# A change to a kernel

A Trainium2 kernel in raw Bass. Each change is traced through the code before it is run; then its result is given, and at the end why.

## The inputs

From the reference program:

~~~python
D_MODEL = 1024
BATCH = 1
SEQ = 256
DEPTH = 2
N_MIXERS = 3
BLOCK = 128
RMS_EPS = 1e-6
SWA_HEADS = 16
SWA_KV_HEADS = 2
SWA_HEAD_DIM = 64
SWA_WINDOW = 128
REL_BUCKETS = 32
REL_MAX_DIST = 128
SB_HEADS = 16
SB_HEAD_DIM = 64
MLA_HEADS = 16
MLA_NOPE_DIM = 64
MLA_ROPE_DIM = 32
MLA_V_DIM = 64
MLA_Q_RANK = 384
MLA_KV_RANK = 256
ROPE_THETA = 10000.0
FFN_DIM = 2816
N_EXPERTS = 8
TOP_K = 2
EXPERT_DIM = 3584
kernel_name = 'hybrid_swa_stickbreak_mla_moe_trunk'
_drawn_inputs = setup_inputs
def setup_inputs(seed: int = 0) -> dict:
    key = jax.random.key(seed)
    ks = jax.random.split(key, 24)
    f32 = jnp.float32
    nA, nB, nC = _n_layers_of(0), _n_layers_of(1), _n_layers_of(2)
    n_dense, n_moe = len(range(0, DEPTH, 2)), len(range(1, DEPTH, 2))
    def w(k, shape, fan_in):
        return jax.random.normal(k, shape, f32) * (fan_in ** -0.5)
    def gain(k, shape):
        return 1.0 + 0.02 * jax.random.normal(k, shape, f32)
    qkv_a = (SWA_HEADS + 2 * SWA_KV_HEADS) * SWA_HEAD_DIM
    mla_down = MLA_Q_RANK + MLA_KV_RANK + MLA_ROPE_DIM
    return {
        'x': jax.random.normal(ks[0], (BATCH, SEQ, D_MODEL), f32),
        'rel_bias': 0.5 * jax.random.normal(ks[1], (REL_BUCKETS, SWA_HEADS), f32),
        'attn_norm': gain(ks[2], (DEPTH, D_MODEL)),
        'ffn_norm': gain(ks[3], (DEPTH, D_MODEL)),
        'final_norm': gain(ks[4], (D_MODEL,)),
        'swa_w_qkv': w(ks[5], (nA, D_MODEL, qkv_a), D_MODEL),
        'swa_b_qkv': 0.02 * jax.random.normal(ks[6], (nA, qkv_a), f32),
        'swa_sinks': 0.5 * jax.random.normal(ks[7], (nA, SWA_HEADS), f32),
        'swa_w_o': w(ks[8], (nA, SWA_HEADS * SWA_HEAD_DIM, D_MODEL), SWA_HEADS * SWA_HEAD_DIM),
        'sb_w_qkv': w(ks[9], (nB, D_MODEL, 3 * SB_HEADS * SB_HEAD_DIM), D_MODEL),
        'sb_w_o': w(ks[10], (nB, SB_HEADS * SB_HEAD_DIM, D_MODEL), SB_HEADS * SB_HEAD_DIM),
        'mla_w_down': w(ks[11], (nC, D_MODEL, mla_down), D_MODEL),
        'mla_q_norm': gain(ks[12], (nC, MLA_Q_RANK)),
        'mla_w_uq': w(ks[13], (nC, MLA_Q_RANK, MLA_HEADS * (MLA_NOPE_DIM + MLA_ROPE_DIM)), MLA_Q_RANK),
        'mla_kv_norm': gain(ks[14], (nC, MLA_KV_RANK)),
        'mla_w_ukv': w(ks[15], (nC, MLA_KV_RANK, MLA_HEADS * (MLA_NOPE_DIM + MLA_V_DIM)), MLA_KV_RANK),
        'mla_w_o': w(ks[16], (nC, MLA_HEADS * MLA_V_DIM, D_MODEL), MLA_HEADS * MLA_V_DIM),
        'ffn_w_gate': w(ks[17], (n_dense, D_MODEL, FFN_DIM), D_MODEL),
        'ffn_w_up': w(ks[18], (n_dense, D_MODEL, FFN_DIM), D_MODEL),
        'ffn_w_down': w(ks[19], (n_dense, FFN_DIM, D_MODEL), FFN_DIM),
        'moe_router': w(ks[20], (n_moe, D_MODEL, N_EXPERTS), D_MODEL),
        'moe_w_gate': w(ks[21], (n_moe, N_EXPERTS, D_MODEL, EXPERT_DIM), D_MODEL),
        'moe_w_up': w(ks[22], (n_moe, N_EXPERTS, D_MODEL, EXPERT_DIM), D_MODEL),
        'moe_w_down': w(ks[23], (n_moe, N_EXPERTS, EXPERT_DIM, D_MODEL), EXPERT_DIM),
    }
def setup_inputs(seed=0):
    import zlib
    import numpy as np
    out = dict(_drawn_inputs(seed))
    spreads = {}
    factors = {'final_norm': 2.872, 'swa_sinks': 5.349}
    for name, (base, spread) in spreads.items():
        noise = np.random.default_rng([zlib.crc32(name.encode()), seed]).standard_normal(out[name].shape)
        drawn = base * np.exp(spread * noise) if base else spread * noise
        out[name] = __import__('jax').numpy.asarray(drawn.astype(out[name].dtype))
    for name, factor in factors.items():
        out[name] = (out[name] * factor).astype(out[name].dtype)
    return out
~~~

## The kernel

This version passes the check below. Parts that the changes do not touch are left out, as marked.

~~~python
from contextlib import ExitStack
import numpy as np
import concourse.bass as bass
from concourse import mybir
F32 = mybir.dt.float32
F32R = mybir.dt.float32r
I32 = mybir.dt.int32
U32 = mybir.dt.uint32
ALU = mybir.AluOpType
ACT = mybir.ActivationFunctionType
AX = mybir.AxisListType
P = 128
SEQ, D = 256, 1024
TB = SEQ // P
DT = D // P
HALF = 512
DH = D // HALF
# ... lines 18 to 21 left out
GROUP = 4
# ... lines 23 to 25 left out
E, EDIM = 8, 3584
BT = HALF // P
QUAD = 32
GROUPS = P // QUAD
CHUNKS = 3
CAP = CHUNKS * QUAD
SPAN = EDIM // GROUPS
# ... lines 33 to 35 left out
SPAN_TILES = SPAN // P
OUT = D // GROUPS
SLOTS = 8
SLOT = EDIM
LOADS = 2 * DT + 2 * GROUPS
LANDED = (16, 32, 48)
LIGHT = (1, 7)
LIGHT_CHUNKS = 2
LIGHT_CAP = LIGHT_CHUNKS * QUAD
HEAVY_BEFORE = E - len(LIGHT)
RANKS = [LIGHT.index(n) + HEAVY_BEFORE if n in LIGHT else n - sum(m < n for m in LIGHT) for n in range(E)]
PASSES = 1 + -(-(SEQ - LIGHT_CAP) // LIGHT_CAP)
assert LIGHT[-1] == E - 1
def chunks(i):
    return CHUNKS if isinstance(i, int) and i % E not in LIGHT else LIGHT_CHUNKS
def ahead_of(i, heavy, light):
    if isinstance(i, int):
        return sum(light if e in LIGHT else heavy for e in range(i))
# ... lines 54 to 61 stand in the diff
SOFT_TOP = 30.0
LATE = 3
NORMS = [("attn_norm", 0), ("ffn_norm", 0), ("attn_norm", 1), ("ffn_norm", 1), ("final_norm", None)]
NORM_ORDER = [(tb, dh) for dh in range(DH) for tb in range(TB)]
HALF_T = DT // 2
# ... lines 67 to 114 left out
C_IDENT, C_TRI, C_BEFORE, C_FLIP, C_IOTA = 0, P, 2 * P, 3 * P, 4 * P
C_DESC = C_IOTA + SEQ
C_TOKEN = C_DESC + E
C_SLOT = C_TOKEN + 3 * TB
# ... lines 119 to 132 left out
    for tb in range(TB):
# ... lines 134 to 155 left out
        self.at, self.fills, self.frees, self.next = {}, [0] * 8, [0] * 8, 0
    def use(self, key, bank=None, counted=True):
        if bank is None:
            bank = self.next
            self.next = (bank + 1) % 8
        self.at[key] = (bank, self.fills[bank], self.frees[bank])
        self.fills[bank] += 1
        self.frees[bank] += counted
LAST = H // GROUP - 1
def plan():
# ... lines 166 to 182 left out
        for t, bank in enumerate(banks):
# ... lines 184 to 194 left out
    for tb, bank in enumerate((4, 5)):
        u.use(("wo0", 0, tb), bank)
    u.use(("oT0", 1), 6)
    for tb, bank in enumerate((2, 7)):
# ... lines 199 to 204 left out
        for j, bank in enumerate(banks):
# ... lines 206 to 217 left out
    for tb in range(TB):
# ... lines 219 to 223 left out
    for j, bank in ((2, 6), (3, 2)):
# ... lines 225 to 234 left out
        for tb in range(TB):
# ... lines 236 to 239 left out
        for tb in range(TB):
            u.use(("wo1", dh, tb), (4, 5, 0, 1)[2 * dh + tb])
    transposed("xT", (2, 3, 6, 7))
    u.use("quad logits", 4)
    u.use("logits", 5)
    u.use("places", 0)
# ... lines 246 to 257 stand in the diff
    frees = [b - a for a, b in zip(frees, u.frees)]
    return u.at, fills, frees
USES, FILLS, FREES = plan()
SKIPPED = [(kind, b) for kind in ("g", "u") for b in range(2 * LIGHT_CHUNKS, 2 * CHUNKS)] + [("y", 1)]
# ... lines 262 to 268 stand in the diff
    def __init__(self, engine, sem):
        self.engine, self.sem, self.n, self.i, self.each = engine, sem, 0, None, 0
    def mark(self, instruction):
        instruction.then_inc(self.sem, 1)
# ... lines 273 to 275 left out
    def loop(self, i, first, each):
        self.i, self.each = i, each
        self.n -= first * each
# ... lines 279 to 283 left out
def build(nc, a):
    ctx = ExitStack()
    with ctx:
        def sb(name, shape, dt=F32):
            return ctx.enter_context(nc.sbuf_tensor(name, shape, dt))
        def sem(name):
            return ctx.enter_context(nc.semaphore(name))
# ... lines 291 to 332 left out
        item_expert = sb("item_expert", [P, E], I32)
        pcol = sb("pcol", [P, TB, 1])
        top = sb("top", [P, TB, E])
        top_at = sb("top_at", [P, TB, E], U32)
        token = sb("token", [P, TB, 3])
        next_slots = sb("next_slots", [P, 3])
# ... lines 339 to 346 stand in the diff
        split_size = 2 * SPLIT * unit_size
        input_size = 2 * DT * SEQ
        with nc.sbuf_tensor("split_area", [P, split_size + input_size + 6 * HALF], F32R) as split_area:
            pass
# ... lines 351 to 367 left out
        before = consts[:, C_BEFORE:C_BEFORE + P]
        flip = consts[:, C_FLIP:C_FLIP + P]
        iota = consts[:, C_IOTA:C_IOTA + SEQ]
# ... lines 371 to 414 left out
        act_up = work[:, 0:CHUNKS * SPAN].rearrange("p (c f) -> p c f", c=CHUNKS)
        w0 = CHUNKS * SPAN
        place = work[:, w0:w0 + TB * CAP].rearrange("p (t s) -> p t s", t=TB)
        w0 += TB * CAP
        x_gained = [work[:, w0 + n * HALF:w0 + (n + 1) * HALF] for n in range(TB)]
        w0 = (SLOTS // 2) * SLOT
        gathered = late_area[:, w0:w0 + DT * CAP].rearrange("p (t s) -> p t s", t=DT)
        w0 = split_size + input_size
        hidden_turned = late_area[:, w0:w0 + CHUNKS * SPAN].rearrange("p (c f) -> p c f", c=CHUNKS)
        y_sb = qT[:, 0:CHUNKS, 0:OUT]
        h_rows = kv_area[:, 0:CHUNKS * OUT].rearrange("p (c n) -> p c n", c=CHUNKS)
        quad_logits = kv_area[:, D:D + SEQ]
        place_back = kv_area[:, D:D + CHUNKS * SEQ].rearrange("p (c s) -> p c s", c=CHUNKS)
        slot_rows = consts[:, C_SLOT:C_SLOT + CHUNKS]
        minus_slot_rows = consts[:, C_SLOT + CHUNKS:C_SLOT + 2 * CHUNKS]
# ... lines 430 to 440 stand in the diff
        hidden_ready = sem("hidden_ready")
        next_rows_ready = sem("next_rows_ready")
        gathered_ready = sem("gathered_ready")
        x_added = sem("x_added")
        place_back_ready = sem("place_back_ready")
# ... lines 446 to 452 left out
        psum_full = [sem(f"psum_full{n}") for n in range(8)]
        psum_free = [sem(f"psum_free{n}") for n in range(8)]
# ... lines 455 to 501 left out
        items_ready = sem("items_ready")
        order_ready = sem("order_ready")
        place_ready = sem("place_ready")
# ... lines 505 to 514 stand in the diff
        stored = sem("stored")
        def begin(pe, key, i=None):
            b, _, n = USES[key]
            if looped(key):
                pe.wait_ge(psum_free[b], ahead_of(i, FREES[b], LIGHT_FREES[b]) + n)
            elif n > 0:
                pe.wait_ge(psum_free[b], n)
            return bank[:, b, :]
        def filled(ins, key):
            ins.then_inc(psum_full[USES[key][0]], 1)
        def full(eng, key, i=None):
            b, n, _ = USES[key]
            eng.wait_ge(psum_full[b], ahead_of(i, FILLS[b], LIGHT_FILLS[b]) + (n + 1) if looped(key) else n + 1)
            return bank[:, b, :]
        def freed(ins, key):
            ins.then_inc(psum_free[USES[key][0]], 1)
# ... lines 531 to 539 stand in the diff
                full(eng, key)
            else:
                eng.wait_ge(units_used, COUNTED[n])
        def load_used(eng, m, i):
            if m in LOAD_ENDS:
                full(eng, load_end(m, i), i)
            else:
                eng.wait_ge(loads_used, i * LOAD_COUNTED[-1] + LOAD_COUNTED[m])
# ... lines 548 to 558 left out
        def make_high_halves(act, n):
            r, c = n % RAW, narrow.get(n, HALF)
            act.wait_ge(raw_full[r], 16)
            for part, signal in ((0, half_high), (1, high_done)):
                tiles = slice(part * HALF_T // 2, (part + 1) * HALF_T // 2)
                nc.scalar.copy(high[n % SPLIT][:, tiles, 0:c], raw[r][:, tiles, 0:c]).then_inc(signal, 1)
        def make_low_halves(dve, n, halves):
            r, c = n % RAW, narrow.get(n, HALF)
            for part, made, signal in ((0, half_high, half_low), (1, high_done, low_done)):
                dve.wait_ge(made, halves if part == 0 else n + 1)
                tiles = slice(part * HALF_T // 2, (part + 1) * HALF_T // 2)
# ... lines 570 to 605 left out
        def _(sp):
            for tb in range(TB):
                sp.dma_start(x[:, tb, :], a["x"][0, tb * P:(tb + 1) * P, :]).then_inc(x_loaded[tb], 16)
            def load(n, dst, src):
                if n >= RAW:
                    sp.wait_ge(low_done, n - RAW + 1)
                sp.dma_start(dst, src).then_inc(raw_full[n % RAW], 16)
            def row_half(n, w, k, c0, c1):
                r0 = k * HALF_T * P
# ... lines 615 to 624 left out
            def quarters(n, w, c0):
                for k in range(2):
                    for dh in range(DH):
                        m, r0, lo = n + DH * k + dh, k * HALF_T * P, c0 + dh * HALF
                        load(m, raw[m % RAW][:, :, :],
                             w[r0:r0 + HALF_T * P, lo:lo + HALF].rearrange("(t p) n -> p t n", p=P))
            def rows(n, w, r0, r1):
# ... lines 632 to 637 left out
            sp.dma_start(consts[:, P:C_COLS], a["consts"][:, P:C_COLS]).then_inc(consts_loaded, 16)
            deep_half(AT["q0"] + 2, w, HALF)
            sp.wait_ge(rows_stored, 16)
            sp.dma_start(hankel,
                         bass.AP(bias_dram, 1, [[1, P], [2 * WINDOW, H], [1, WINDOW]])).then_inc(hankel_loaded, 16)
# ... lines 643 to 655 left out
            def slot_clear(m):
                if m < SLOTS // 2:
                    last = -(-(m + 1) * SLOT // unit_size)
                    sp.wait_ge(low_done, N_MOE - RAW + last)
                else:
                    full(sp, ("wo1", 0 if m == SLOTS // 2 else DH - 1, TB - 1))
            def expert_loads(e, i):
                for m in range(LOADS):
                    if m >= SLOTS:
                        load_used(sp, m - SLOTS, 0 if i is None else i)
                    elif i is None:
                        slot_clear(m)
                    else:
                        load_used(sp, m - SLOTS + LOADS, i - 1)
                    slot, arrived = slots[m % SLOTS], load_full[m % SLOTS]
                    if m < 2 * DT:
                        kind, t = ("gate", "up")[m // DT], m % DT
                        src = a["moe_w_" + kind][0][bass.ds(e, 1), t * P:(t + 1) * P, :].rearrange("o d f -> (o d) f")
                        sp.dma_start(slot, src).then_inc(arrived, 16)
                        continue
                    w = a["moe_w_down"][0][bass.ds(e, 1), :, :].rearrange("o (p r) d -> (o p) (r d)", p=P)
                    c0 = (m - 2 * DT) * SLOT
                    sp.dma_start(slot, w[:, c0:c0 + SLOT]).then_inc(arrived, 16)
            def expert_of(n):
                return sp.value_load(item_expert[0:1, n], min_val=0, max_val=E - 1)
            expert_loads(0, None)
            sp.wait_ge(order_ready, 1)
            for n in range(1, E):
                expert_loads(expert_of(slice(n, n + 1)), n)
            sp.wait_ge(items_ready, 1)
            items = sp.value_load(n_items[0:1, 0:1], min_val=E, max_val=PASSES * E)
            with sp.If(items > E):
# ... lines 688 to 696 stand in the diff
                        sp.wait_ge(half_scaled, 1)
                    else:
                        sp.wait_ge(h_ready, TB * GROUPS * (len(NORMS) - 1 - LATE) + DH * tb + dh + 1)
                    cols = slice(dh * HALF, (dh + 1) * HALF)
                    sp.dma_start(a["out"][0, tb * P:(tb + 1) * P, cols], h[:, tb, cols]).then_inc(stored, 16)
            sp.wait_ge(stored, 16 * TB * DH)
        @block.gpsimd
        def _(pool):
# ... lines 705 to 707 left out
            nc.gpsimd.affine_select(out=ident, in_=ones[:, :], compare_op=ALU.is_equal, fill=0.0, base=0, pattern=[[-1, P]],
                                    channel_multiplier=1).then_inc(ident_set, 1)
            nc.gpsimd.memset(minus_ones, -1.0).then_inc(ones_set, 1)
            taken(pool, "bias rows")
# ... lines 712 to 727 left out
            taken(pool, "columns")
# ... lines 729 to 733 left out
            nc.gpsimd.tensor_tensor(router[:, :, 0:E], router[:, :, 0:E],
                                    gains[3].unsqueeze(2).to_broadcast([P, DT, E]), ALU.mult).then_inc(router_ready, 1)
            for n in range(FT):
                pool.wait_ge(fail_ready, n + 1)
                if n >= 2:
                    for half in range(2):
                        full(pool, ("z", n - 2, half))
                nc.gpsimd.tensor_copy(fail_high[n % 2], soft[n % 2]).then_inc(fail_high_ready, 1)
# ... lines 742 to 749 stand in the diff
                for c in range(CHUNKS):
# ... lines 751 to 774 stand in the diff
            def load_gain(k):
                name, layer = NORMS[k]
                row = a[name].rearrange("(o d) -> o d", o=1) if layer is None else a[name][layer:layer + 1]
                if k > LATE:
                    act.wait_ge(h_ready, TB * GROUPS * (k - LATE))
# ... lines 780 to 784 left out
            def added(name):
                return lambda tb, dh: taken(act, (name, dh, tb))
# ... lines 787 to 809 left out
            def late_norm(k, name, unit, next_table, between=None):
                added = lambda tb, dh: taken(act, (name, dh, tb))
# ... lines 812 to 978 left out
            def routed_part(j):
                b = full(act, ("xT", j))
                freed(nc.scalar.copy(routed[:, 2 * j:2 * j + 2, :].rearrange("p t s -> p (t s)"), b), ("xT", j))
# ... lines 982 to 985 left out
            nc.scalar.activation(picks[:, 5, :], picks[:, 4, :], ACT.Exp).then_inc(gap_exp, 1)
            nc.scalar.preload_act_table(ACT.Silu)
            def item(i):
# ... lines 989 to 995 stand in the diff
                    p = full(act, ("y", 1), i)
                    freed(nc.scalar.copy(y_sb[:, 2, :], p[:, 0:OUT]), ("y", 1))
            b = full(act, ("first gather", 0))
            freed(nc.scalar.copy(gathered[:, 0:4, :], b[:, 0:4 * CAP].rearrange("p (t s) -> p t s", t=4)), ("first gather", 0))
            for n in range(E - 1):
                item(n)
            act.wait_ge(items_ready, 1)
            items = act.value_load(n_items[0:1, 0:1], min_val=E, max_val=PASSES * E)
            with act.Fori(E - 1, items) as i:
                item(i)
# ... lines 1006 to 1016 left out
        def _(dve):
# ... lines 1018 to 1024 left out
            def add_to_x(key, tb, dh, i=None, scale=None):
                b = full(dve, key, i)
                part = x[:, tb, dh * HALF:(dh + 1) * HALF]
                if scale is None:
                    ins = V.tensor_tensor(part, part, b, ALU.add)
                else:
                    ins = V.scalar_tensor_tensor(part, b, scale, part, ALU.mult, ALU.add)
                freed(ins, key)
# ... lines 1033 to 1036 left out
            def norm(k, name=None, unit=None):
# ... lines 1038 to 1047 left out
                def scaled(tb, quarters=range(GROUPS)):
                    for q in quarters:
                        rows, gain = [v.rearrange("p (t q f) -> p q t f", q=GROUPS, f=QUAD)[:, q, :, :]
                                      for v in (x[:, tb, :], gain_row[:, :])]
                        V.scalar_tensor_tensor(h[:, tb, q * OUT:(q + 1) * OUT].rearrange("p (t f) -> p t f", f=QUAD), rows,
                                               rstd[:, k, tb:tb + 1], gain, ALU.mult, ALU.mult).then_inc(h_ready, 1)
# ... lines 1054 to 1077 left out
            def input_part_low(name, j):
                inputs[0] += 1
                dve.wait_ge(input_high_ready, inputs[0])
                part = slice(2 * j, 2 * j + 2)
# ... lines 1082 to 1092 left out
            def row_scales(k, unit=None):
# ... lines 1094 to 1100 left out
                V.tensor_tensor(diagonal, ident.unsqueeze(1).to_broadcast([P, TB, P]),
                                rstd[:, k, :].unsqueeze(2).to_broadcast([P, TB, P]), ALU.mult).then_inc(diagonal_ready, 1)
# ... lines 1103 to 1153 left out
            V.tensor_scalar(minus_sinks[:, :].rearrange("p (g f j) -> p g f j", g=H // GROUP, f=2),
                            sinks[:, :].rearrange("p (g j f) -> p g f j", g=H // GROUP, f=2),
                            -1.0, None, ALU.mult).then_inc(minus_sinks_ready, 1)
            spread_scales(0)
            b = full(dve, "columns")
            V.tensor_scalar(first_biases[:, :], b[:, 0:2], SCALE, None, ALU.mult).then_inc(first_biases_ready, 1)
# ... lines 1160 to 1170 left out
            def biased(g):
# ... lines 1172 to 1174 left out
                for kind, c0, c1 in (("s1", 0, 2 * P), ("s0", 2 * P, 3 * P)):
                    for half in range(2):
                        first = GROUP * g + half
# ... lines 1178 to 1205 left out
            V.tensor_tensor(qT[:, 0:2, :], b.rearrange("p (t s) -> p t s", t=2), by_token(spread),
                            ALU.mult).then_inc(first_queries_ready, 1)
# ... lines 1208 to 1248 left out
            for kind, b in block_order(FFN_BLOCKS):
                if whole_depth(("ffn", kind, b)):
                    for c in range(2):
                        cols = slice(c * HALF, (c + 1) * HALF)
                        n = AT[("ffn", kind, b)] + c
                        if kind == "gate":
                            halves_added(("fg", b, c), n, f_gate[:, cols])
                            gate = f_gate[:, cols].rearrange("p (t s) -> p t s", t=2)
                            V.tensor_tensor(gate, gate, by_token(spread), ALU.mult).then_inc(gate_scaled, 1)
                        else:
# ... lines 1259 to 1262 left out
                            V.tensor_tensor(f_prod[:, cols], f_silu[:, cols], f_up[:, cols], ALU.mult).then_inc(prod_ready, 1)
# ... lines 1264 to 1285 left out
                elif kind == "down" and b < FFN_BLOCKS - 2:
                    ffn_low(b + 1)
                    if b == 1:
                        V.tensor_scalar(mask_scale[:, :], ident, -MASKED, None, ALU.mult).then_inc(masks_ready, 1)
# ... lines 1290 to 1293 left out
            for j in range(FT // 2):
                if j >= 2:
                    sums = head_sums[j % 2]
                    halves_added(("q1", j), AT["q1"] + j, sums)
                    V.scalar_tensor_tensor(qT[:, 2 * j:2 * j + 2, :], sums.rearrange("p (t s) -> p t s", t=2), SCALE,
                                           by_token(spread), ALU.mult, ALU.mult).then_inc(heads_ready, 1)
# ... lines 1300 to 1306 left out
            def keys_scaled(j):
                V.tensor_tensor(kT[:, 2 * j:2 * j + 2, :], head_sums[j % 2].rearrange("p (t s) -> p t s", t=2),
                                by_token(spread), ALU.mult).then_inc(heads_ready, 1)
# ... lines 1310 to 1360 left out
            def link(ins):
                steps.mark(ins)
                steps.settle()
# ... lines 1364 to 1377 left out
            taken(dve, "logits")
            for tb in range(TB):
                ins = V.max(top[:, tb, :], logits[:, tb, :])
            link(ins)
            for tb in range(TB):
                ins = V.max_index(top_at[:, tb, :], top[:, tb, :], logits[:, tb, :])
            link(ins)
            link(V.tensor_copy(R[2], top_at[:, :, :]))
            V.tensor_tensor(K[4], top[:, :, 1], top[:, :, 0], ALU.subtract).then_inc(gap_ready, 1)
            expert = iota[:, 0:E].unsqueeze(1).to_broadcast([P, TB, E])
            for n, chosen in ((0, R[1]), (1, R[4])):
                ins = V.tensor_tensor(chosen, expert, R[2][:, :, n:n + 1].to_broadcast([P, TB, E]), ALU.is_equal)
            link(ins)
# ... lines 1391 to 1393 left out
            link(V.scalar_tensor_tensor(first_posm, b[:, 0:TB * E].rearrange("p (t e) -> p t e", t=TB), 1.0, R[6],
                                        ALU.add, ALU.mult))
            for tb in range(TB):
                ins = V.tensor_scalar(place[:, tb, :], iota[:, 1:CAP + 1], first_posm[:, tb, 0:1], None, ALU.is_equal)
            ins.then_inc(place_ready, 1)
            last_scaled[2]()
            def at_pass(n):
                return slice(n % E, n % E + 1) if isinstance(n, int) else bass.ds(n & (E - 1), 1)
            def choose(e):
                steps.mark(V.tensor_copy(pcol[:, :, :], posm[:, :, e]))
                steps.settle()
                for tb in range(TB):
                    ins = V.tensor_scalar(place[:, tb, :], iota[:, 1:CAP + 1], pcol[:, tb, :], None, ALU.is_equal)
# ... lines 1407 to 1411 left out
            def slots_spread():
                steps.settle()
                for j in range(GROUPS):
# ... lines 1415 to 1430 stand in the diff
                choose_weights(at_pass(i + 1))
                p = full(dve, "next", i)
                freed(V.tensor_copy(next_slots[0:CAP, :], p[0:CAP, 0:3]), "next")
                taken(dve, "next", i)
                slots_spread()
                for c in range(CHUNKS):
                    V.scalar_tensor_tensor(next_row[c][:, :], next_sum[:, c, 0:1], float(GROUPS), quarter[:, c:c + 1],
                                           ALU.mult, ALU.add).then_inc(next_rows_ready, 1)
                for b in range(2 * chunks(i)):
                    p = full(dve, ("u", b), i)
                    taken(dve, ("g", b), i)
                    weight = slot_sum[:, b // 2, 1:2]
                    hidden_part = by_rows_of_down(swiglu_part(b))
                    freed(V.scalar_tensor_tensor(hidden_part, from_bank(p), weight, hidden_part, ALU.mult, ALU.mult), ("u", b))
                    taken(dve, ("u", b), i)
                    V.transpose(hidden_turned[:, b // 2, b % 2 * PART:(b % 2 + 1) * PART],
                                swiglu_part(b)).then_inc(hidden_ready, 1)
                dve.wait_ge(rows_gathered, i * (16 * CHUNKS) + 16 * CHUNKS)
# ... lines 1449 to 1461 stand in the diff
                V.tensor_tensor(part, part, bank[:, first:first + 2, 0:OUT], ALU.add).then_inc(x_added, 1)
            def items_ordered():
                link(V.scalar_tensor_tensor(order_key[:, :], by_expert[:, 2 * TB, :], float(E), tie, ALU.mult, ALU.subtract))
                link(V.tensor_tensor(item_at[:, :, :], order_key[:, :].unsqueeze(1).to_broadcast([P, E, E]),
                                     order_key[:, :].unsqueeze(2).to_broadcast([P, E, E]), ALU.is_gt))
                link(V.tensor_reduce(order_rank[:, :], item_at[:, :, :], axis=AX.X, op=ALU.add))
                link(V.tensor_tensor(item_at[:, :, :], order_rank[:, :].unsqueeze(1).to_broadcast([P, E, E]),
                                     rank_row.unsqueeze(2).to_broadcast([P, E, E]), ALU.is_equal))
                rows = [P, 2 * TB + 2, E, E]
                link(V.tensor_tensor(item_parts[:, :, :, :], by_expert[:, :, :].unsqueeze(2).to_broadcast(rows),
                                     item_at[:, :, :].unsqueeze(1).to_broadcast(rows), ALU.mult))
                link(V.tensor_reduce(by_item[:, :, :], item_parts[:, :, :, :], axis=AX.X, op=ALU.add))
                V.tensor_copy(item_expert[:, :], item_experts).then_inc(order_ready, 1)
                link(V.tensor_tensor(order_key[:, :], item_counts, cap_row, ALU.subtract))
                link(V.tensor_reduce(crowd[:, 0:1], order_key[:, :], axis=AX.X, op=ALU.max))
                for n in range(1, PASSES):
                    V.tensor_scalar(crowd[:, n:n + 1], crowd[:, 0:1], float((n - 1) * LIGHT_CAP), float(E), ALU.is_gt, ALU.mult)
                link(V.memset(crowd[:, PASSES:PASSES + 1], float(E)))
                link(V.tensor_reduce(crowd[:, PASSES + 1:PASSES + 2], crowd[:, 1:PASSES + 1], axis=AX.X, op=ALU.add))
                V.tensor_copy(n_items[:, :], crowd[:, PASSES + 1:PASSES + 2]).then_inc(items_ready, 1)
            V.tensor_copy(by_expert[:, 2 * TB + 1, :], iota[:, 0:E])
            freed(V.tensor_copy(by_expert[:, 2 * TB, :], b[:, TB * E:(TB + 1) * E]), "places")
            taken(dve, "places")
            dve.wait_ge(gap_exp, 1)
            link(V.tensor_scalar(K[6], K[5], 1.0, None, ALU.add))
            link(V.reciprocal(K[7], K[6]))
            link(V.tensor_tensor(K[8], K[5], K[7], ALU.mult))
            link(V.tensor_tensor(R[7], R[1], wide(K[7]), ALU.mult))
            link(V.tensor_tensor(R[8], R[4], wide(K[8]), ALU.mult))
            link(V.tensor_tensor(first_comb, R[7], R[8], ALU.add))
            weights_of(first_comb[:, :, 0:1])
            b = full(dve, ("first gather", 1))
            freed(V.tensor_copy(gathered[:, 4:8, :], b[:, 0:4 * CAP].rearrange("p (t s) -> p t s", t=4)), ("first gather", 1))
            b = full(dve, "first slots")
            freed(V.tensor_copy(next_slots[0:CAP, :], b[0:CAP, 0:3]), "first slots")
            taken(dve, "first slots")
            slots_spread()
# ... lines 1499 to 1505 stand in the diff
                steps.loop(i, E - 1, 7)
# ... lines 1507 to 1513 stand in the diff
                V.tensor_tensor(total_sq[:, tb:tb + 1], sumsq[:, tb, 0:1], sumsq[:, tb, 1:2],
                                ALU.add).then_inc(total_sq_ready, 1)
            def root_inverse(tb):
                dve.wait_ge(root_ready, TB * k + tb + 1)
                V.reciprocal(rstd[:, k, tb:tb + 1], root[:, tb:tb + 1]).then_inc(rstd_ready, 1)
            def half_scaled_here(tb, dh):
                cols = slice(dh * HALF, (dh + 1) * HALF)
                V.scalar_tensor_tensor(h[:, tb, cols], x[:, tb, cols], rstd[:, k, tb:tb + 1], gain_row[:, cols],
                                       ALU.mult, ALU.mult).then_inc(h_ready, 1)
# ... lines 1523 to 1536 left out
            V.tensor_tensor(x_gained[1], x[:, 1, HALF:D], gain_row[:, HALF:D], ALU.mult).then_inc(half_gained, 1)
# ... lines 1538 to 1541 left out
        def _(pe):
            def mm(out, lhsT, rhs, start, stop, **kw):
                return nc.tensor.matmul(out, lhsT, rhs, start=start, stop=stop, **kw)
# ... lines 1545 to 1594 left out
            def tokens(tb):
                return slice(tb * P, (tb + 1) * P)
# ... lines 1597 to 1689 left out
            def keys_and_values_flipped():
# ... lines 1691 to 1693 left out
                for tb in range(TB):
                    ins = mm(b[:, tb * P:(tb + 1) * P], kv_rows[:, tb, 0:KV * HD], flip, tb == 0, tb == TB - 1,
                             skip_group_check=True)
# ... lines 1697 to 1796 left out
            def ffn_down(b):
                n0 = AT[("ffn", "down", b)]
                pe.wait_ge(f_low_ready, b + 1)
                for k in range(end(("ffn", "down", b)) - n0 + 1):
# ... lines 1801 to 1806 left out
                    for tb, s, dh in steps:
                        key = ("fy", dh, tb)
                        first = b == 0 and k == 0 and s == 0
# ... lines 1810 to 1834 left out
            def sb_scores(n):
# ... lines 1836 to 1844 left out
                for half in range(2):
                    diagonal = z[half].rearrange("p (k s) -> p k s", k=TB)[:, :, 0:P]
                    ins = mm(diagonal, mask_scale[:, :], mask_tri[:, :].unsqueeze(1).to_broadcast([P, TB, P]), False, False,
                             skip_group_check=True)
# ... lines 1849 to 1865 left out
            def sb_sums(n):
                pe.wait_ge(fail_high_ready, n + 1)
                pe.wait_ge(fail_low_ready, n + 1)
                for half in range(2):
                    b = bank[:, USES[("z", n, half)][0], :]
                    parts = (fail_high[n % 2][:, half, :], fail_low[n % 2][:, half, :])
# ... lines 1872 to 1933 left out
            for t in range(DT):
# ... lines 1935 to 1937 left out
                ins = mm(b[j * QUAD:(j + 1) * QUAD, 0:SEQ], router[:, t, :], routed[:, t, :], t < 4, t >= 4,
                         skip_group_check=True)
# ... lines 1940 to 1942 left out
            for tb in range(TB):
                ins = mm(b[:, tb * E:(tb + 1) * E], quad_logits[:, tokens(tb)], fold, tb == 0, tb == TB - 1,
                         skip_group_check=True)
# ... lines 1946 to 1953 left out
            def quad(j):
                return slice(j * QUAD, (j + 1) * QUAD)
            def first_gather():
                outs = [begin(pe, ("first gather", part)) for part in range(2)]
                for tb in range(TB):
                    pe.wait_ge(h_ready, GROUPS * (tb + 1))
                    for part in range(2):
                        for n in range(HALF_T):
                            for q in range(GROUPS):
                                c0 = q * OUT + (part * HALF_T + n) * QUAD
                                ins = mm(outs[part][quad(q), n * CAP:(n + 1) * CAP], h[:, tb, c0:c0 + QUAD], place[:, tb, :],
                                         tb == 0 and n == 0, tb == TB - 1, skip_group_check=True)
                        if tb == TB - 1:
                            filled(ins, ("first gather", part))
            def slot_sums(key, i=None):
                b = begin(pe, key, i)
                for tb in range(TB):
                    for c in range(CHUNKS):
                        ins = mm(b[quad(c), 0:3], place[:, tb, quad(c)], token[:, tb, :], tb == 0, tb == TB - 1,
                                 skip_group_check=True)
                filled(ins, key)
# ... lines 1975 to 1980 left out
            def gate_or_up(kind, m0, i):
                def part(b, t, w):
                    key = (kind, b)
                    out = begin(pe, key, i) if t == 0 else bank[:, USES[key][0], :]
                    w = w.rearrange("p (j f r) -> p j f r", j=GROUPS, f=QUAD)
                    for j in range(GROUPS):
                        ins = mm(out[quad(j), 0:PART].rearrange("p (f r) -> p f r", f=QUAD), gathered[:, t, quad(b // 2)],
                                 w[:, j, :, b % 2 * TURNS:(b % 2 + 1) * TURNS], t == 0, t == DT - 1,
                                 skip_group_check=True)
                    if t == DT - 1:
                        filled(ins, key)
                    return ins
                joint, parts = DT if kind == "g" else DT - 2, 2 * chunks(i)
                for t in range(joint):
                    w = load(m0 + t, i)
                    for b in range(parts):
                        ins = part(b, t, w)
                    load_done(ins, m0 + t)
                last = [(t, load(m0 + t, i)) for t in range(joint, DT)]
                for b in range(parts):
                    for t, w in last:
# ... lines 2002 to 2008 stand in the diff
                    order = [(s, c) for s in range(SPAN_TILES) for c in range(chunks(i))]
                    if j == GROUPS - 1:
                        order.sort(key=lambda sc: (min(sc[0], SPAN_TILES // 2 + 1), sc[1] * (sc[0] > SPAN_TILES // 2)))
                    for s, c in order:
                        if s == SPAN_TILES // 2 and w[1] is None:
                            w[1] = load(m + 1, i)
                        n = j * SPAN_TILES + s
                        if n % (BLOCKS // 2) == 0:
                            pe.wait_ge(hidden_ready, ahead_of(i, 2 * CHUNKS, 2 * LIGHT_CHUNKS) + (2 * c + n // (BLOCKS // 2) + 1))
                        first, final = (j, s) == (0, 0), (j, s) == (GROUPS - 1, SPAN_TILES - 1)
                        key = ("y", c // 2)
                        out = begin(pe, key, i) if first and c != 1 else bank[:, USES[key][0], :]
                        cols = slice(c % 2 * OUT, (c % 2 + 1) * OUT)
                        for q in range(GROUPS):
                            part, c0 = divmod(s * D + q * OUT, SLOT)
                            ins = mm(out[quad(q), cols], hidden_turned[:, c, n * QUAD:(n + 1) * QUAD], w[part][:, c0:c0 + OUT],
                                     first and c != 1, final, skip_group_check=True)
                        if final and c > 0:
                            filled(ins, key)
# ... lines 2028 to 2033 stand in the diff
                else:
                    pe.wait_ge(gathered_ready, i * CHUNKS)
                gate_or_up("g", 0, i)
                pe.wait_ge(place_ready, i + 2)
# ... lines 2038 to 2048 stand in the diff
                    for c in range(LIGHT_CHUNKS):
                        for q in range(GROUPS):
                            ins = mm(bank[:, tb * GROUPS + q, 0:OUT], place_back[quad(q), c, tokens(tb)],
                                     y_sb[quad(q), c, :], c == 0, c == LIGHT_CHUNKS - 1, skip_group_check=True)
                    ins.then_inc(scattered, 1)
            keep_clock(("first gather", 1), 1)
# ... lines 2055 to 2057 left out
            slot_sums("first slots")
            for n in range(E - 1):
                item(n, n == 0)
            pe.wait_ge(items_ready, 1)
            items = pe.value_load(n_items[0:1, 0:1], min_val=E, max_val=PASSES * E)
            with pe.Fori(E - 1, items) as i:
                item(i)
            last_scattered(items - 1)
# ... lines 2066 to 2068 left out
def kernel(**inputs):
# ... lines 2070 to 2075 left out
    a = {name: nc.dram_tensor(f"in_{name}", v.shape, F32, kind="ExternalInput").ap() for name, v in arrays.items()}
    a["out"] = nc.dram_tensor("result", (1, SEQ, D), F32, kind="ExternalOutput").ap()
    build(nc, a)
    result = run_bass_kernel_spmd(nc, [{f"in_{name}": v for name, v in arrays.items()}], core_ids=[0])
    return result.results[0]["result"]
~~~

## The check

Each version is built for the chip and then run in the instruction-level simulator with its race detector on. The run must end, and the outputs must be finite and agree with the reference within bounds. A version can fail by a data race, a semaphore race, a deadlock, NaN or inf, wrong values, a read of memory that it has not written, or a refusal by the build. The simulator fills memory that was never written with NaN and refuses most reads of bytes that still belong to an earlier tile.

## Change 1, to the kernel above

~~~diff
--- before.py
+++ after.py
@@ -54,8 +54,6 @@
     return i * light + HEAVY_BEFORE * (heavy - light)
 QKV_TILES = (H + 2 * KV) * HD // P
 OTHERS = QKV_TILES + 2 * DT
-SUMS = 16 * CHUNKS
-SUM_STARTS = 16 * (TB + 1)
 EPS = 1e-6
 SCALE = HD ** -0.5
 MASKED = -1e30
@@ -246,12 +244,17 @@
     u.use(("first gather", 0), 1)
     u.use(("first gather", 1), 5)
     u.use("first slots", 7)
+    for q in range(GROUPS):
+        u.fills[q] -= 1
+        u.frees[q] -= 1
     fills, frees = list(u.fills), list(u.frees)
     for kind in ("g", "u"):
         for b in range(2 * CHUNKS):
             u.use((kind, b), b)
         if kind == "g":
             u.use("next", 7)
+    for q in range(GROUPS):
+        u.use(("back", q), q)
     for n in range(2):
         u.use(("y", n), 6 + n)
     fills = [b - a for a, b in zip(fills, u.fills)]
@@ -262,7 +265,7 @@
 SKIPS = [sum(USES[key][0] == b for key in SKIPPED) for b in range(8)]
 LIGHT_FILLS = [n - less for n, less in zip(FILLS, SKIPS)]
 LIGHT_FREES = [n - less for n, less in zip(FREES, SKIPS)]
-IN_LOOP = {"g", "u", "y", "next"}
+IN_LOOP = {"g", "u", "y", "next", "back"}
 def looped(key):
     return (key if isinstance(key, str) else key[0]) in IN_LOOP
 class Steps:
@@ -339,8 +342,6 @@
         next_sum = sb("next_sum", [P, CHUNKS, 3])
         slot_sum = sb("slot_sum", [P, CHUNKS, 3])
         quarter = sb("quarter", [P, CHUNKS])
-        slot_spare = sb("slot_spare", [P, CHUNKS])
-        slot_row = [sb(f"slot_row{c}", [P, 1], I32) for c in range(CHUNKS)]
         slot_token = sb("slot_token", [P, CHUNKS])
         next_row = [sb(f"next_row{c}", [P, 1], I32) for c in range(CHUNKS)]
         n_items = sb("n_items", [P, 1], I32)
@@ -430,11 +431,8 @@
         bank = ctx.enter_context(nc.psum_tensor("bank", [P, 8, HALF], F32))
         bias_dram = nc.dram_tensor("bias_dram", [H, 2 * WINDOW], F32)
         h_dram = nc.dram_tensor("h_dram", [SEQ * GROUPS, OUT], F32)
-        sum_dram = nc.dram_tensor("sum_dram", [(SEQ + CAP) * GROUPS, OUT], F32)
         def whole_rows(dram, r0, r1):
             return dram[r0 * GROUPS:r1 * GROUPS, :].rearrange("(r q) n -> r (q n)", q=GROUPS)
-        def sum_rows(r0, r1):
-            return whole_rows(sum_dram, r0, r1)
         load_full = [sem(f"load_full{n}") for n in range(SLOTS)]
         loads_used = sem("loads_used")
         scattered = sem("scattered")
@@ -505,10 +503,7 @@
         h_stored = sem("h_stored")
         weights_ready = sem("weights_ready")
         rows_gathered = sem("rows_gathered")
-        slots_ready = sem("slots_ready")
         pool_steps = sem("pool_steps")
-        summed = sem("summed")
-        x_back = sem("x_back")
         act_steps = sem("act_steps")
         dve_steps = sem("dve_steps")
         eps_set = sem("eps_set")
@@ -531,9 +526,6 @@
         def taken(eng, key, i=None):
             b, _, n = USES[key]
             eng.wait_ge(psum_free[b], ahead_of(i, FREES[b], LIGHT_FREES[b]) + (n + 1) if looped(key) else n + 1)
-        def results_copied(eng, i):
-            b, _, n = USES["next"]
-            eng.wait_ge(psum_free[b], ahead_of(i + 1, FREES[b], LIGHT_FREES[b]) + n)
         def used(eng, n):
             key = ENDS[n]
             if key is not None:
@@ -688,9 +680,6 @@
                 with sp.Fori(E, items, E) as before_pass:
                     with sp.Fori(0, E) as n:
                         expert_loads(expert_of(bass.ds(n, 1)), before_pass + n)
-            sp.wait_ge(summed, (items - 1) * SUMS + SUM_STARTS)
-            for tb in range(TB):
-                sp.dma_start(x[:, tb, :], sum_rows(tb * P, (tb + 1) * P)).then_inc(x_back, 16)
             for tb in range(TB):
                 for dh in range(DH):
                     if (tb, dh) == (1, 1):
@@ -742,8 +731,6 @@
             for tb in range(TB):
                 pool.wait_ge(h_ready, (tb + 1) * GROUPS)
                 pool.dma_start(whole_rows(h_dram, tb * P, (tb + 1) * P), h[:, tb, :]).then_inc(h_stored, 16)
-                pool.dma_start(sum_rows(tb * P, (tb + 1) * P), x[:, tb, :]).then_inc(summed, 16)
-            pool.dma_start(sum_rows(SEQ, SEQ + CAP), x[0:CAP, 0, :]).then_inc(summed, 16)
             pool.wait_ge(h_stored, 16 * TB)
             def rows_for_next(i):
                 pool.wait_ge(next_rows_ready, i * CHUNKS + CHUNKS)
@@ -751,24 +738,11 @@
                     pool.sem_inc(pool_steps, 1)
                     pool.indirect_dma_start(out=h_rows[:, c, :], out_offset=None, in_=h_dram[:, :],
                                             in_offset=bass.IndirectOffsetOnAxis(next_row[c][:, 0:1], 0)).then_inc(rows_gathered, 16)
-            def results_added(i):
-                pool.wait_ge(slots_ready, i * CHUNKS + CHUNKS)
-                pool.wait_ge(summed, i * SUMS + SUM_STARTS)
-                taken(pool, ("y", 0), i)
-                results_copied(pool, i)
-                for c in range(CHUNKS):
-                    pool.sem_inc(pool_steps, 1)
-                    pool.indirect_dma_start(out=sum_dram[:, :],
-                                            out_offset=bass.IndirectOffsetOnAxis(slot_row[c][:, 0:1], 0),
-                                            in_=y_sb[:, c, :], in_offset=None, compute_op=ALU.add).then_inc(summed, 16)
             for n in range(E - 1):
                 rows_for_next(n)
-                if n < E - 2:
-                    results_added(n)
             pool.wait_ge(items_ready, 1)
             items = pool.value_load(n_items[0:1, 0:1], min_val=E, max_val=PASSES * E)
             with pool.Fori(E - 1, items) as i:
-                results_added(i - 1)
                 rows_for_next(i)
         @block.scalar
         def _(act):
@@ -989,7 +963,6 @@
                 for b in range(2 * chunks(i)):
                     p = full(act, ("g", b), i)
                     freed(nc.scalar.activation(by_rows_of_down(swiglu_part(b)), from_bank(p), ACT.Silu), ("g", b))
-                act.wait_ge(summed, i * SUMS + SUM_STARTS)
                 p = full(act, ("y", 0), i)
                 freed(nc.scalar.copy(y_sb[:, 0:2, :], p.rearrange("p (c n) -> p c n", c=2)), ("y", 0))
                 if chunks(i) == CHUNKS:
@@ -1415,16 +1388,23 @@
                     for c in range(CHUNKS):
                         ins = V.tensor_copy(next_sum[j * QUAD:(j + 1) * QUAD, c, :], next_slots[c * QUAD:(c + 1) * QUAD, :])
                 link(ins)
-            def item(i):
-                dve.wait_ge(summed, i * SUMS + SUM_STARTS)
+            def rows_placed(parts):
+                link(V.tensor_scalar(slot_token[:, :], slot_sum[:, :, 2], -float(SEQ), float(SEQ), ALU.mult, ALU.add))
+                link(V.tensor_tensor(slot_token[:, :], slot_token[:, :], slot_sum[:, :, 0], ALU.add))
+                for c in parts:
+                    ins = V.tensor_scalar(place_back[:, c, :], iota, slot_token[:, c:c + 1], None, ALU.is_equal)
+                ins.then_inc(place_back_ready, 1)
+            def results_added(i):
+                for q in range(GROUPS):
+                    p = full(dve, ("back", q), i).rearrange("p (t n) -> p t n", t=TB)
+                    part = x[:, :, q * OUT:(q + 1) * OUT]
+                    freed(V.tensor_tensor(part, part, p, ALU.add), ("back", q))
+            def item(i, first=False):
+                if not first:
+                    rows_placed(range(chunks(i - 1) if isinstance(i, int) else CHUNKS))
                 link(V.tensor_copy(slot_sum[:, :, :], next_sum[:, :, :]))
-                link(V.tensor_tensor(slot_spare[:, :], slot_sum[:, :, 2], minus_slot_rows, ALU.mult))
-                link(V.scalar_tensor_tensor(slot_spare[:, :], slot_sum[:, :, 0], float(GROUPS), slot_spare[:, :],
-                                            ALU.mult, ALU.add))
-                link(V.tensor_tensor(slot_spare[:, :], slot_spare[:, :], slot_rows, ALU.add))
-                for c in range(CHUNKS):
-                    rows = slot_spare if c < chunks(i) else slot_rows
-                    V.tensor_copy(slot_row[c][:, :], rows[:, c:c + 1]).then_inc(slots_ready, 1)
+                if chunks(i) < CHUNKS:
+                    link(V.memset(slot_sum[:, chunks(i):CHUNKS, 2:3], 0.0))
                 here = posm[:, :, at_pass(i)]
                 steps.mark(V.tensor_scalar(here, here, -float(chunks(i) * QUAD), None, ALU.add))
                 choose(at_pass(i + 1))
@@ -1449,13 +1429,8 @@
                 for c in range(CHUNKS):
                     V.transpose(gathered[:, :, c * QUAD:(c + 1) * QUAD],
                                 h_rows[:, c, :].rearrange("p (t f) -> p t f", t=DT)).then_inc(gathered_ready, 1)
-            def last_rows_added():
-                link(V.tensor_scalar(slot_token[:, :], slot_sum[:, :, 2], -float(SEQ), float(SEQ), ALU.mult, ALU.add))
-                link(V.tensor_tensor(slot_token[:, :], slot_token[:, :], slot_sum[:, :, 0], ALU.add))
-                for c in range(LIGHT_CHUNKS):
-                    ins = V.tensor_scalar(place_back[:, c, :], iota, slot_token[:, c:c + 1], None, ALU.is_equal)
-                ins.then_inc(place_back_ready, 1)
-                dve.wait_ge(x_back, 16 * TB)
+                if not first:
+                    results_added(i)
             def row_added(tb, dh):
                 first = tb * GROUPS + 2 * dh
                 part = x[:, tb, dh * HALF:(dh + 1) * HALF].rearrange("p (q n) -> p q n", q=2)
@@ -1499,7 +1474,7 @@
             link(V.tensor_tensor(quarter[:, :], slot_rows, minus_slot_rows, ALU.add))
             items_ordered()
             for n in range(E - 1):
-                item(n)
+                item(n, n == 0)
             dve.wait_ge(items_ready, 1)
             items = dve.value_load(n_items[0:1, 0:1], min_val=E, max_val=PASSES * E)
             with dve.Fori(E - 1, items) as i:
@@ -1507,7 +1482,7 @@
                 item(i)
                 steps.end()
             steps.after(items - 1)
-            last_rows_added()
+            rows_placed(range(LIGHT_CHUNKS))
             k = len(NORMS) - 1
             def sums_added(tb):
                 dve.wait_ge(sumsq_ready, len(NORM_ORDER) * k + DH * (tb + 1))
@@ -2002,7 +1977,21 @@
                         ins = part(b, t, w)
                         if b == parts - 1:
                             load_done(ins, m0 + t)
-            def expert_down(i):
+            def results_back(i):
+                pe.wait_ge(place_back_ready, i)
+                taken(pe, ("y", 0), i - 1)
+                if not isinstance(i, int) or chunks(i - 1) == CHUNKS:
+                    taken(pe, ("y", 1), i - 1 if isinstance(i, int) else E - 2)
+                parts = chunks(i - 1) if isinstance(i, int) else CHUNKS
+                outs = [begin(pe, ("back", q), i) for q in range(GROUPS)]
+                for tb in range(TB):
+                    for c in range(parts):
+                        for q in range(GROUPS):
+                            ins = mm(outs[q][:, tb * OUT:(tb + 1) * OUT], place_back[quad(q), c, tokens(tb)],
+                                     y_sb[quad(q), c, :], (tb, c) == (0, 0), c == parts - 1, skip_group_check=True)
+                            if (tb, c) == (TB - 1, parts - 1):
+                                filled(ins, ("back", q))
+            def expert_down(i, first):
                 for j in range(GROUPS):
                     m = 2 * DT + 2 * j
                     w = [load(m, i), None]
@@ -2028,6 +2017,8 @@
                         if s == SPAN_TILES // 2 and c == chunks(i) - 1:
                             load_done(ins, m)
                     load_done(ins, m + 1)
+                    if j == 1 and not first:
+                        results_back(i)
             def item(i, first=False):
                 if first:
                     taken(pe, ("first gather", 0))
@@ -2038,11 +2029,13 @@
                 pe.wait_ge(weights_ready, i + 2)
                 slot_sums("next", i)
                 gate_or_up("u", DT, i)
-                expert_down(i)
+                expert_down(i, first)
             def last_scattered(i):
-                pe.wait_ge(place_back_ready, 1)
+                pe.wait_ge(place_back_ready, i + 1)
                 for b in range(2 * CHUNKS):
                     taken(pe, ("u", b), i if b < 2 * LIGHT_CHUNKS else E - 2)
+                for q in range(GROUPS):
+                    taken(pe, ("back", q), i)
                 taken(pe, ("y", 0), i)
                 taken(pe, "next", i)
                 for tb in range(TB):
~~~

### Trace

1. Hunks in order.
 - SUMS and SUM_STARTS go.
 - `plan()` lowers `u.fills[q]` and `u.frees[q]` by one for q 0..3 before the snapshot, and adds `("back", q)` on banks 0..3 after the "u" uses. "back" joins IN_LOOP.
 - slot_spare, slot_row, sum_dram, `sum_rows`, slots_ready, summed, x_back and `results_copied` go.
 - SP no longer reloads x.
 - Pool loses the x stores and `results_added`.
 - ACT loses its `summed` wait before writing y_sb.
 - DVE gains `rows_placed` (slot_token, place_back), `results_added` (x += banks 0..3) and a memset of slot_sum column 2. `item` gets `first`.
 - PE gains `results_back` after j == 1 of `expert_down`, and new waits in `last_scattered`.

2. Removed names: are any still used? The printed readers of summed, x_back, slots_ready, slot_row and `sum_rows` are all in removed lines. `slot_rows` and `minus_slot_rows` stay for `quarter`. Nothing printed is left dangling.

3. Contents of place_back. A filled slot gives -256*1 + 256 + token = token, and an empty one gives 256, outside the row of SEQ positions. In a light item, chunk 2 has its flag set to 0, so it gives 256 + token, which matches nothing. In the register loop `parts` is CHUNKS; at i = 7 the previous item 6 is heavy, so chunk 2 is real. At i = 8 chunk 2 is all zeros against finite y_sb from item 6. The sums are right.

4. Matmul rules in `results_back`. lhsT is `place_back[quad(q), c, tokens(tb)]`, 32 rows by 128, and rhs is `y_sb[quad(q), c, :]`, 32 by 256. Four row tiles write four different banks, so the row-tile collision described on the Trainium skill's PSUM page does not occur. Start is set only at (tb, c) == (0, 0). The whole bank's bits are cleared there, so the tb = 1 columns find clear bits and overwrite first. That is legal.

5. Does ACT overwrite y_sb while PE reads it, now that the `summed` wait is gone? `full(act, ("y", 0), i)` needs the final matmul of j == 3, issued after the back matmuls of j == 1. Matmuls complete in program order by the Trainium skill's TensorE page, so this one is ordered.

6. Does DVE overwrite place_back while PE reads it? `results_added(i)` waits for `full(dve, ("back", q), i)` on all four banks before `rows_placed` of item i+1. The PE wait `place_back_ready >= i` matches one increment per item from item 1. The last wait is i+1 = items, against (items-1) + 1 increments. Both agree.

7. Count for `steps.loop(i, E - 1, 7)`. New marks per looped item: rows_placed 2, slot_sum copy 1, memset 1, `here` 1, choose 1, slots_spread 1, total 7. Old: 4 + 1 + 1 + 1 = 7. The printed marks agree; `choose_weights` is left out and unchanged.

8. Free counts with i-1. In the loop, `taken(pe, ("y", 0), i - 1)` at i = 7 uses 6*light + 6*(heavy-light) rather than five heavy plus one light. Bank 6 holds only ("y", 0) and nothing of SKIPPED, so heavy equals light there. ("y", 1) on bank 7 does differ, but uses the integer E - 2. No error results.

9. The decrement in `plan()`. Let F be the real number of fills of bank 0 before item 0, up to "places". `use` stores `self.fills[bank]` before adding. After the decrement, ("g", 0) stores F-1, ("u", 0) stores F and ("back", 0) stores F+1; FILLS[0] is 3.
 - Item 1: PE has made F + 2 fills (g and u of item 0, no back). g makes F+3; the wait is 3 + (F-1) + 1 = F+3. u: F+4 against 3 + F + 1. back: F+5 against 3 + F+1 + 1. All match.
 - Item 4: before it, F + 2 + 9 = F+11; g makes F+12; the wait is 12 + F. Match.
 - First looped item, 7: before it F+2+18 = F+20; g makes F+21; wait 21 + F. Match.

10. Item 0. `ahead_of(0, ...)` is an empty sum, 0. `full(act, ("g", 0), 0)` waits for psum_full[0] >= (F-1)+1 = F. The real g fill makes F+1. The value F is already reached by "places", whose result DVE takes before the first gather can be built. Is there a substitute increment in item 0? `results_back` runs only under `not first`, no printed dummy fill exists, and the diff alters `filled` nowhere. The same shift holds for banks 1 to 3.

11. Consequence on ACT. After copying ("first gather", 0), `item(0)` has no `summed` wait and reaches `p = full(act, ("g", b), i)` followed by the Silu activation of bank 0. PE begins g only after `taken(pe, ("first gather", 0))`, then must run eight t steps of accumulation into bank 0 before `filled`. Could an earlier wait hide this? Neither `full(act, ("first gather", 0))` nor any printed ACT line follows the g matmuls. ACT therefore reads bank 0 with nothing ordering it after, or apart from, those writes.

12. Same shift in frees, F' real ones. `begin(pe, ("u", 0), 0)` waits psum_free[0] >= F', met before ACT's g read frees F'+1, so PE may overwrite g. `full(dve, ("u", 0), 0)` waits F+1, which g alone meets, and `taken(dve, ("g", 0), 0)` waits F', so swiglu_part can be read before Silu writes it. Blocks b = 4 and 5 on banks 4 and 5 are unshifted.

13. Could a hang come first? Item 0's g and u thresholds on banks 0..3 are lower than needed and later ones are exact. The back chain is y0(i-1) freed, then back matmul, then DVE add, then g(i+1), with no cycle in the printed lines.

14. Weighing: the new y_sb, place_back and x accesses are ordered. The shared decrement suits items 1 onward but leaves item 0's g and u waits on banks 0..3 one short. ACT's first Silu read of bank 0 overlaps unordered PE writes on essentially any schedule. Wrong values would follow, but the detector should meet the unordered PSUM access first. The forecast is a data race in item 0.

Verdict before the run: it fails with a data race (chance of passing: 4 in 100).

### Result

The version failed with a data race.

~~~text
PsumBankConflict: PSUM bank conflict (core 0): Activation READ(bank) and the earlier DVE READ(bank) both use PSUM bank 0, partitions 0-31, and nothing orders them: the earlier instruction is DVE instruction #334 and engine Activation is only synchronized with DVE instructions through #332.
Prior Instruction I-2794 : DVE TensorCopy out=[dt.float32@route_set+176:[[192, 128], [1, 8]]] in=[dt.float32@bank_set+16:[[4096, 128], [1, 8]]]  update:S[psum_free0]++1
Current Instruction I-1936 : ACT Activation wait:S[psum_full0]>=26 out=[dt.float32@work_set:[[4608, 128], [1, 448]]] in=[dt.float32@bank_set:[[4096, 128], [1, 14], [14, 32]], 0, 1, 0] func=ActivationFunctionType.Silu  update:S[psum_free0]++1
~~~

## Trying a fix

Step 10 found this fault, with its shift in frees in step 12. ACT's Silu waits `psum_full0` >= 26, the fill of "places", whose copy is DVE's I-2794. The real g fill is number 27. Item 0 alone needs one more on banks 0..3.

~~~diff
--- before.py
+++ after.py
@@ -267,4 +267,6 @@
 LIGHT_FREES = [n - less for n, less in zip(FREES, SKIPS)]
 IN_LOOP = {"g", "u", "y", "next", "back"}
+def restored(i, b):
+    return int(isinstance(i, int) and i == 0 and b < GROUPS)
 def looped(key):
     return (key if isinstance(key, str) else key[0]) in IN_LOOP
@@ -512,5 +514,5 @@
             b, _, n = USES[key]
             if looped(key):
-                pe.wait_ge(psum_free[b], ahead_of(i, FREES[b], LIGHT_FREES[b]) + n)
+                pe.wait_ge(psum_free[b], ahead_of(i, FREES[b], LIGHT_FREES[b]) + (n + restored(i, b)))
             elif n > 0:
                 pe.wait_ge(psum_free[b], n)
@@ -520,5 +522,5 @@
         def full(eng, key, i=None):
             b, n, _ = USES[key]
-            eng.wait_ge(psum_full[b], ahead_of(i, FILLS[b], LIGHT_FILLS[b]) + (n + 1) if looped(key) else n + 1)
+            eng.wait_ge(psum_full[b], ahead_of(i, FILLS[b], LIGHT_FILLS[b]) + (n + 1 + restored(i, b)) if looped(key) else n + 1)
             return bank[:, b, :]
         def freed(ins, key):
@@ -526,5 +528,5 @@
         def taken(eng, key, i=None):
             b, _, n = USES[key]
-            eng.wait_ge(psum_free[b], ahead_of(i, FREES[b], LIGHT_FREES[b]) + (n + 1) if looped(key) else n + 1)
+            eng.wait_ge(psum_free[b], ahead_of(i, FREES[b], LIGHT_FREES[b]) + (n + 1 + restored(i, b)) if looped(key) else n + 1)
         def used(eng, n):
             key = ENDS[n]
~~~

Item 0's g and u waits on banks 0..3 now ask for the fills and frees really made: F+1 and F+2 for fills. Items 1 onward and the register loop add zero and stay exact, so no hang should arise. SP's waits that go through `full` gain the same correction. The remaining risk is a fault in left-out lines, or in the new place_back and y_sb traffic, that this race hid. Chance of passing: 80 in 100.

The patched version deadlocked.

~~~text
DeadlockException: Deadlock detected!
simulate(): machine quiescent with 18 timeline(s) still parked — deadlock:
  core 0 I-12221: parked on SemWait { wait: SyncWait { sync_type: semaphore, id: 108, ant_name: Some("loads_used"), wait_mode: sem_ge_imm, wait_value: Some(19), wait_reg: None }, receive_overhead_ns: 0 }
  core 0 I-1337: parked on SemWait { wait: SyncWait { sync_type: semaphore, id: 111, ant_name: Some("next_rows_ready"), wait_mode: sem_ge_imm, wait_value: Some(6), wait_reg: None }, receive_overhead_ns: 8 }
  core 0 I-1948: parked on SemWait { wait: SyncWait { sync_type: semaphore, id: 134, ant_name: Some("psum_full6"), wait_mode: sem_ge_imm, wait_value: Some(15), wait_reg: None }, receive_overhead_ns: 8 }
  core 0 I-1950: parked on DeviceAcquire { device: Engine { engine: Activation, component: WAIT_STAGE }, role: OTHER, parts: DeviceParts { mask: 65535, mode: 0 } }
[cut]
~~~

### A second try, on top of the first

The first fault is gone: no bank conflict is reported, and a second fault that it hid now shows. ACT's `psum_full6` >= 15 fits ("y", 0) of item 0. SP's `loads_used` >= 19 likely is load 20, so PE stopped after load 19, just where `if j == 1 and not first:` stands. The change gave `expert_down` a parameter `first`, but its inner loop assigns `first, final = (j, s) == (0, 0), ...`. After j == 1 the name is False, so `results_back(0)` runs in item 0. There `taken(pe, ("y", 0), i - 1)` adds `ahead_of(-1, ...)`, an empty sum, and waits for the free of item 0's own y, whose fill comes only at j == 3. ACT, PE, DVE and Pool then stand still. The parameter needs a name of its own. No other printed function rebinds `first` before testing the parameter.

~~~diff
--- before.py
+++ after.py
@@ -1994,5 +1994,5 @@
                             if (tb, c) == (TB - 1, parts - 1):
                                 filled(ins, ("back", q))
-            def expert_down(i, first):
+            def expert_down(i, opening):
                 for j in range(GROUPS):
                     m = 2 * DT + 2 * j
@@ -2020,5 +2020,5 @@
                             load_done(ins, m)
                     load_done(ins, m + 1)
-                    if j == 1 and not first:
+                    if j == 1 and not opening:
                         results_back(i)
             def item(i, first=False):
~~~

`opening` stays True throughout item 0, so no back matmul runs there. That is what the restored counts of banks 0..3 assume, and DVE's first `results_added` is in item 1. Later items and the register loop already called `results_back` and still do. Their counts were recounted as exact, but items 1 onward have not run yet, so a race on place_back or y_sb, or a fault in left-out lines, could still appear. Chance of passing: 84 in 100.

The patched version passed the check.

The run confirms that both patches together clear the reported bank conflict and the deadlock; the version was not run on a chip. They cure both faults and give up no overlap and no part of the change. Try 1's "no hang should arise" proved false. Its "SP's waits that go through `full` gain the same correction" guesses at the left-out `load_end`; item 0's ends are likely on banks that `restored` leaves alone.

## Why change 1 failed

A threshold must exceed every count that the semaphore can reach before the awaited event. Subtracting in `plan()` allows for the "back" use that item 0 lacks, but also lowers item 0's own g and u thresholds. Before the change each bank had the same uses in every heavy item, item 0 included, and nothing was subtracted, so g's wait lay above the fills made before item 0.

The second rule is Python's: a parameter assigned inside its function no longer holds what the caller passed. `expert_down` already assigned `first` at each step of its inner loop, where it marks the start of the accumulation. This was harmless while `expert_down` took only `i`. The change made the same name mean item 0 and tested it after the inner loop, so PE waited for a free that depends on its own later matmuls.

A chip would be harmed by the first fault. By the Trainium skill's PSUM page, two engines in one bank and quadrant collide even as two reads, and colliding reads mostly get wrong data. By the code, Silu may also take bank 0 before g is complete. By the code, the second fault would leave PE waiting for good. Neither was run on a chip. Both cases are decided by the order of the code.

The trace in hindsight. The forecast of a data race in item 0 was right. Steps 9 and 10 decided it with the threshold arithmetic: one short in item 0, where "The value F is already reached by "places"".

Step 10 is false in "whose result DVE takes before the first gather can be built": only the `first_posm` read precedes `place_ready`. The `by_expert` copy of the same bank follows it, and that is the reported partner.

Step 10 also takes `results_back` to run "only under `not first`" as the caller's value, and step 13 finds "no cycle in the printed lines". Both miss that `first` is reassigned within `expert_down`; the deadlock after the first patch showed it. Step 9's "no back" for item 0 holds only once that name is mended.

Step 14 expected "ACT's first Silu read of bank 0 overlaps unordered PE writes"; the pair met first was that read and a DVE read.

Step 12's short waits for u and for the g free are further faults of the same shift; `restored` corrects them in the patched version. Step 7 rested on the left-out `choose_weights`; the patched version leaves the 7 alone and passed.

To carry over. When a counted use is added to a loop whose first trip skips it, compute the first trip's thresholds separately from the later ones, and check that no increment from before the loop already meets them; list every read of the bank's previous contents, not only the first. When a flag is added as a parameter, check that the function's body does not assign the same name before the flag is tested.
